# Two-layer network with RWKV, S5 and mLSTM branches between feed-forward blocks

A Trainium2 kernel in Tile, and a series of changes to it. Each change is traced through the code, then its result is given.

`run` goes through two layers, each a feed-forward block, a mixer with mLSTM, S5 and RWKV branches, a merge of the three, and a second feed-forward block. Weights and activations are split into a high and a low `float32r` part, and `mm3` sums three products in PSUM; `big` and `small` hand out four banks each. Queued background jobs compute modulation vectors and, in `s5_table`, sine and cosine tables that go to DRAM. In `rwkv` each stream `s` builds keys and transposes (`KR`, `BT`, `AM`), solves a triangular system, scans four chunks and, if it is in `outs`, normalises the result through `rsqrt`. The framework orders engines from the recorded reads and writes of each tile, and a tile waits for its first write until a slot of its tag is free.

## The inputs

The reference program's inputs, by name, type and shape:

~~~text
x: float32 [1, 256, 1024]
c: float32 [1, 1024]
ctx: float32 [1, 256, 1024]
c_ctx: float32 [1024]
ada_w: float32 [2, 1024, 9216]
ada_b: float32 [2, 9216]
ln_g: float32 [2, 3, 1024]
ln_b: float32 [2, 3, 1024]
ffn_w_gate: float32 [2, 2, 1024, 2816]
ffn_w_up: float32 [2, 2, 1024, 2816]
ffn_w_down: float32 [2, 2, 2816, 1024]
w_in: float32 [2, 1024, 6288]
conv_w: float32 [2, 3, 3, 1920]
rw_w0: float32 [2, 2, 384]
rw_w_up: float32 [2, 2, 64, 384]
rw_a0: float32 [2, 2, 384]
rw_a_up: float32 [2, 2, 64, 384]
rw_g_up: float32 [2, 128, 384]
rw_k_k: float32 [2, 384]
rw_k_a: float32 [2, 384]
rw_r_k: float32 [2, 6, 64]
rw_gn_g: float32 [2, 384]
rw_gn_b: float32 [2, 384]
s5_a_re: float32 [2, 2, 16, 64]
s5_a_im: float32 [2, 2, 16, 64]
s5_log_dt: float32 [2, 2, 16]
s5_b_re: float32 [2, 2, 16, 64, 16]
s5_b_im: float32 [2, 2, 16, 64, 16]
s5_c_re: float32 [2, 2, 16, 16, 64]
s5_c_im: float32 [2, 2, 16, 16, 64]
s5_d: float32 [2, 256]
s5_glu_w: float32 [2, 256, 256]
s5_glu_b: float32 [2, 256]
ml_gate_b: float32 [2, 2, 2, 4]
ml_norm_g: float32 [2, 384]
up_rw: float32 [2, 384, 1024]
up_s5: float32 [2, 256, 1024]
up_ml: float32 [2, 384, 1024]
br_gate_b: float32 [2, 3072]
w_out: float32 [2, 1024, 1024]
~~~

## The kernel

This version passes the check below. Parts that the changes do not touch are left out, as marked.

~~~python
import numpy as np
import concourse.bass as bass
import concourse.tile as tile
from concourse import mybir
F32 = mybir.dt.float32
F32R = mybir.dt.float32r
AF = mybir.ActivationFunctionType
OP = mybir.AluOpType
AX = mybir.AxisListType.X
PSUM = bass.MemoryType.PSUM
DRAM = bass.MemoryType.DRAM
ALPHA = 4.0 ** 0.25
LN_EPS = 1e-5
GN_EPS = 64e-5
CDEC = float(np.exp(np.float64(-0.5)))
TWO_PI = float(2 * np.pi)
TP_HI = 6.28125
PI_DN = 3.1415925
LN2 = float(np.log(2.0))
MAGIC = 12582912.0
C_ID, C_MASK, C_BLK, C_BLKM, C_ONE, C_I64, C_J64, C_SEG, C_IOTA, C_EPS = 0, 128, 256, 384, 512, 640, 704, 768, 1024, 1280
NC = 1284
PM = {}
_n = 0
for _k, _w in (("conv", 17 * 9), ("w0", 6), ("a0", 6), ("kk", 3), ("ka", 3), ("rk", 3), ("gng", 3), ("gnb", 3),
               ("are", 16), ("aim", 16), ("ldt", 16), ("glub", 2), ("s5d", 2), ("mlg", 3), ("brb", 24), ("glb", 1),
               ("lora", 768), ("gup", 384), ("b", 4 * 256), ("c", 4 * 256), ("glu", 512)):
    PM[_k] = _n
    _n += _w
NPM, NPA1 = _n, PM["b"]
NPA = 2 * 120
def constants():
    c = np.zeros((128, NC), np.float32)
    p = np.arange(128)
    c[:, C_ID:C_ID + 128] = np.eye(128)
    s, t = p[:, None] % 64, p[None, :] % 64
    c[:, C_MASK:C_MASK + 64] = (s < t)[:, :64]
# ... lines 38 to 40 left out
    c[:, C_ONE:C_ONE + 128] = 1.0 / 1024
    c[:, C_I64:C_I64 + 64] = (s[:, :1] == np.arange(64)[None])
    c[:, C_J64:C_J64 + 64] = (s[:, :1] == 63 - np.arange(64)[None])
    c[:, C_SEG:C_SEG + 256] = (np.arange(256) % 64 != 0)[None]
    c[:, C_IOTA:C_IOTA + 256] = np.arange(1, 257)[None]
    c[:, C_EPS] = LN_EPS
    c[:, C_EPS + 1] = GN_EPS
# ... lines 48 to 73 left out
    def col(a):
        return a.reshape(-1, 128).T
# ... lines 76 to 78 left out
        def put(k, a, rows=128):
            pm[l, :rows, PM[k]:PM[k] + a.shape[1]] = a
# ... lines 81 to 107 left out
class Net:
    def __init__(self, tc, I, out, dump=None):
        self.tc, self.nc, self.I, self.out = tc, tc.nc, I, out
        self.dump = dump or (lambda *a: None)
        self.bg = []
    def background(self, n):
        for _ in range(n):
            if self.bg:
                self.bg.pop(0)()
    def split(self, x, hi, lo, eng=None):
        nc = self.nc
        nc.scalar.activation(hi, x, AF.Copy)
        (eng or nc.vector).tensor_tensor(lo, x, hi.bitcast(F32), op=OP.subtract)
    def weights(self, src, shape=(8, 128), lo_eng=None):
        nc = self.nc
        n = shape[0] * shape[1]
        raw = self.wp.tile([128, 1024], F32, name="wraw", tag="wraw", bufs=3)[:, :n]
        nc.sync.dma_start(raw, src)
        hi = self.wp.tile([128, 1024], F32R, name="whi", tag="whi", bufs=2)[:, :n]
        lo = self.wp.tile([128, 1024], F32R, name="wlo", tag="wlo", bufs=2)[:, :n]
        self.split(raw, hi, lo, lo_eng)
        r = "p (k c) -> p k c"
        return hi.rearrange(r, k=shape[0]), lo.rearrange(r, k=shape[0])
    def mm3(self, out, W, X, ks, first=True, last=True):
        nc = self.nc
        wh, wl = W
        n = 3 * len(ks)
        c = 0
        for kw, kx in ks:
            for a, b in ((wh, 0), (wh, 1), (wl, 0)):
                nc.tensor.matmul(out, a[:, kw, :], X(b, kx), start=first and c == 0, stop=last and c == n - 1)
                c += 1
    def big(self, name="big"):
        return self.pp.tile([128, 512], F32, name=name, tag="big", bufs=4)
    def small(self, name="small"):
        return self.pp.tile([128, 512], F32, name=name, tag="small", bufs=4)
    def rsqrt(self, pool, out, x, eps, tag):
        nc = self.nc
        s = pool.tile([128, x.free_size()], F32, name="rs_s", tag="rsq_" + tag, bufs=1)
        if eps:
            nc.vector.tensor_scalar(x, x, eps, None, op0=OP.add)
        nc.scalar.activation(s, x, AF.Sqrt)
        nc.vector.reciprocal(out, s)
        nc.vector.tensor_tensor(s, out, out, op=OP.mult)
        nc.vector.tensor_tensor(s, s, x, op=OP.mult)
        nc.vector.tensor_scalar(s, s, -0.5, 1.5, op0=OP.mult, op1=OP.add)
        nc.vector.tensor_tensor(out, out, s, op=OP.mult)
    def ada_tile(self, pool, l, o, vecs):
        nc = self.nc
        w = pool.tile([128, 1024], F32, name="adaw", tag="adaw", bufs=3)
        nc.sync.dma_start(w, self.I["ada"][l, o])
        for v in vecs:
            junk = pool.tile([128, 1024], mybir.dt.bfloat16, name="junk", tag="junk", bufs=2)
            acc = pool.tile([128, 1], F32, name="acc", tag="acc", bufs=4)
            nc.vector.scalar_tensor_tensor(junk, w, 1.0, self.sc[:, v, :], op0=OP.mult, op1=OP.mult, accum_out=acc)
            nc.vector.tensor_tensor(self.mod[l][:, v, o:o + 1], acc, self.pa[:, l * 120 + o:l * 120 + o + 1], op=OP.add)
    def load_silu_c(self, pool):
        nc = self.nc
        self.sc = pool.tile([128, 2, 1024], F32, name="sc", tag="sc", bufs=1)
        nc.sync.dma_start(self.sc.rearrange("p v k -> p (v k)"), self.I["cv"].rearrange("v k -> (v k)").unsqueeze(0).to_broadcast([128, 2048]))
        nc.scalar.activation(self.sc, self.sc, AF.Silu)
    def m(self, l, v, j):
        return self.mod[l][:, v, 8 * j:8 * j + 8]
    def post_norm(self, pool, t, l, j, tok, nxt):
# ... lines 172 to 176 left out
        s = pool.tile([128, 512], F32, name="lns", tag="lns", bufs=2)
# ... lines 178 to 182 left out
        q = pool.tile([128, 512], F32, name="lnq", tag="lns", bufs=2)
        for k in range(8):
            nc.vector.tensor_tensor(t[:, k, a:b], t[:, k, a:b], pm[:, :n], op=OP.subtract)
            x = q if k == 0 else pool.tile([128, 512], F32, name="lnx", tag="lnx", bufs=2)
# ... lines 187 to 191 left out
        rstd = pool.tile([128, 512], F32, name="rstd", tag="rstd", bufs=1)
# ... lines 193 to 201 left out
        gs = pool.tile([128, 2, 8], F32, name="gs", tag="gs", bufs=1)
        bs = pool.tile([128, 2, 8], F32, name="bs", tag="bs", bufs=1)
        ga = pool.tile([128, 2, 8], F32, name="ga", tag="ga", bufs=1)
# ... lines 205 to 212 left out
        for k in range(8):
            nc.vector.tensor_tensor(t[:, k, a:b], t[:, k, a:b], rstd[:, :n], op=OP.mult)
            u = pool.tile([128, 512], F32, name="lnu", tag="lnx", bufs=2)
# ... lines 216 to 219 left out
            r = pool.tile([128, 512], F32, name="lnr_", tag="lnw", bufs=2)
            nc.gpsimd.tensor_scalar(r[:, a:b], t[:, k, a:b], ga[:, 0, k:k + 1], ga[:, 1, k:k + 1], op0=OP.mult, op1=OP.add)
            nc.sync.dma_start(self.res[k][:, a:b], r[:, a:b])
    def new_u(self):
        self.uh = self.up_.tile([128, 8, 512], F32R, name="uh", tag="uh", bufs=1)
        self.ul = self.up_.tile([128, 8, 512], F32R, name="ul", tag="ul", bufs=1)
        self.res = self.dp.tile([8, 128, 512], F32, name="res", tag="res", bufs=2)
    def U(self, a, b):
        uh, ul = self.uh, self.ul
        return lambda part, k: (ul if part else uh)[:, k, a:b]
    def ffn(self, pool, l, j, tok, vecs, gate, slots):
# ... lines 231 to 233 left out
        hg = pool.tile([128, 2, 8], F32, name="hg", tag="hg", bufs=1)
        t = pool.tile([128, 8, 512], F32, name="t", tag="t", bufs=1)
        done_gate = False
        U = self.U(a, b)
        for f0, f1 in ((0, 8), (8, 16), (16, 22)):
            H = {}
            for f in range(f0, f1):
# ... lines 241 to 246 left out
                s = pool.tile([128, 512], F32, name="s", tag="tmp", bufs=3)
                nc.scalar.activation(s[:, :n], pg[:, :n], AF.Silu)
                nc.vector.tensor_tensor(s[:, :n], s[:, :n], pu[:, :n], op=OP.mult)
                hh = pool.tile([128, 512], F32R, name="hh", tag="h", bufs=22)
                hl = pool.tile([128, 512], F32R, name="hl", tag="h", bufs=22)
# ... lines 252 to 261 left out
            for m in range(8):
                wd = self.weights(self.I["wd"][l, j, m][:, f0:f1, :], (nf, 128))
                py = self.big("py")
                self.mm3(py[:, :n], wd, lambda part, f: H[f][part][:, :n], [(f - f0, f) for f in range(f0, f1)])
                if f0 == 0:
                    x = pool.tile([128, 512], F32, name="rx", tag="rx", bufs=2)
                    nc.sync.dma_start(x[:, a:b], self.res[m][:, a:b])
                else:
                    x = t[:, m, :]
                for v in vecs:
# ... lines 272 to 275 left out
    def ready(self, l, j):
        return self.ada_done[l] >= 8 * j + 8
    def queue_ada(self, pool, l, o0, o1):
        for o in range(o0, o1):
            def f(o=o):
                self.ada_tile(pool, l, o, (0, 1) if l == 0 or o < 40 else (1,))
                self.ada_done[l] = o + 1
            self.bg.append(f)
    def s5_prep(self, pool, l):
        nc, tt = self.nc, self.nc.vector.tensor_tensor
        ts = nc.vector.tensor_scalar
        T = lambda n: pool.tile([128, 16], F32, name=n, tag="s5" + n, bufs=1)
        p = pool.tile([128, 48], F32, name="s5p", tag="s5p", bufs=1)
        nc.sync.dma_start(p, self.I["pm"][l][:, PM["are"]:PM["are"] + 48])
        are, aim, ldt = p[:, 0:16], p[:, 16:32], p[:, 32:48]
        dt, lr, th, k, r, rm = (T(n) for n in ("dt", "lr", "th", "k", "r", "e"))
        self.exp_small(pool, dt, ldt)
        ts(lr, are, -1e-4, None, op0=OP.min)
        tt(th, aim, dt, op=OP.mult)
        tt(rm, lr, dt, op=OP.mult)
        self.exp_small(pool, self.s5m[l], rm)
        rm = self.s5m[l]
        ts(k, th, 1 / TWO_PI, MAGIC, op0=OP.mult, op1=OP.add)
        ts(k, k, -MAGIC, None, op0=OP.add)
        c1, c2 = TP_HI, 0.0019350051879882812
        for n, c in enumerate((c1, c2, TWO_PI - c1 - c2)):
            nc.vector.scalar_tensor_tensor(r if n == 2 else th, k, -c, th, op0=OP.mult, op1=OP.add)
        f, rh, rl, sn, cs = (T(n) for n in ("f", "rh", "rl", "sn", "cs"))
        ts(f, r, 1 / TWO_PI, None, op0=OP.mult)
        ts(rh, r, 1536.0, None, op0=OP.add)
        ts(rh, rh, -1536.0, None, op0=OP.add)
        tt(rl, r, rh, op=OP.subtract)
        self.sincos(nc.vector, sn, cs, r, k)
        a, b, d, e = (T(n) for n in ("a", "b", "d", "e2"))
        tt(a, rm, cs, op=OP.mult)
        ts(a, a, -1.0, None, op0=OP.add)
        tt(b, rm, sn, op=OP.mult)
        tt(d, lr, lr, op=OP.mult)
        tt(e, aim, aim, op=OP.mult)
# ... lines 315 to 322 left out
        tt(e, a, aim, op=OP.mult)
        tt(ci, ci, e, op=OP.subtract)
        tt(ci, ci, d, op=OP.mult)
        for i in range(16):
            self.bg2.append(lambda i=i: self.s5_table(pool, l, i, f, rh, rl))
    def exp_small(self, pool, out, x):
        ts, tt = self.nc.vector.tensor_scalar, self.nc.vector.tensor_tensor
        shape = [128, x.free_size()]
        y, n, p = (pool.tile(shape, F32, name="ex" + k, bufs=1) for k in "ynp")
        i = pool.tile(shape, mybir.dt.int32, name="exi", bufs=1)
        ts(y, x, 88.0, -87.0, op0=OP.min, op1=OP.max)
        ts(n, y, 1.0 / LN2, MAGIC, op0=OP.mult, op1=OP.add)
        ts(n, n, -MAGIC, None, op0=OP.add)
        for c in (0.693359375, LN2 - 0.693359375):
            self.nc.vector.scalar_tensor_tensor(y, n, -c, y, op0=OP.mult, op1=OP.add)
        ts(p, y, 1.0 / 5040, 1.0 / 720, op0=OP.mult, op1=OP.add)
        for c in (1.0 / 120, 1.0 / 24, 1.0 / 6, 0.5, 1.0, 1.0):
            tt(p, p, y, op=OP.mult)
            ts(p, p, c, None, op0=OP.add)
        ts(n, n, 127.0, 8388608.0, op0=OP.add, op1=OP.mult)
        self.nc.vector.tensor_copy(i, n)
        tt(out, p, i.bitcast(F32), op=OP.mult)
    def sincos(self, e, sn, cs, x, t):
        A = self.nc.scalar
        e.tensor_scalar(x, x, PI_DN, -PI_DN, op0=OP.min, op1=OP.max)
        A.activation(sn, x, AF.Sin)
        A.activation(t, x, AF.Sin, scale=0.5)
        e.tensor_tensor(t, t, t, op=OP.mult)
        e.tensor_scalar(cs, t, -2.0, 1.0, op0=OP.mult, op1=OP.add)
    def s5_table(self, pool, l, i, f, rh, rl):
        nc = self.nc
        g = nc.gpsimd
        io = self.cst[:, C_IOTA:C_IOTA + 256]
        c = slice(i, i + 1)
        k, p, q, w = (pool.tile([128, 256], F32, name="tb" + n, bufs=1) for n in "kpqw")
        tab = pool.tile([128, 2, 256], F32, name="tab", tag="tab", bufs=2)
        g.tensor_scalar(k, io, f[:, c], MAGIC, op0=OP.mult, op1=OP.add)
        g.tensor_scalar(k, k, -MAGIC, 1.0, op0=OP.add, op1=OP.mult)
        g.tensor_scalar(p, io, rh[:, c], 0.0, op0=OP.mult, op1=OP.add)
        g.tensor_scalar(w, k, TP_HI, 0.0, op0=OP.mult, op1=OP.add)
        g.tensor_tensor(p, p, w, op=OP.subtract)
        g.tensor_scalar(q, io, rl[:, c], 0.0, op0=OP.mult, op1=OP.add)
        g.tensor_scalar(w, k, TWO_PI - TP_HI, 0.0, op0=OP.mult, op1=OP.add)
        g.tensor_tensor(q, q, w, op=OP.subtract)
        g.tensor_tensor(p, p, q, op=OP.add)
        self.sincos(g, tab[:, 1], tab[:, 0], p, w)
        nc.sync.dma_start(self.tabs[l][i], tab.rearrange("p a t -> p (a t)"))
    def conv(self, pool, ps, rows, w, out, streams):
        nc = self.nc
        W = lambda k: w[:rows, k:k + 1]
        z = pool.tile([128, 512], F32, name="z", tag="z", bufs=2)
        a = 256 * streams[0]
        nc.scalar.activation(z[:rows, a:], ps[:rows, a:], AF.Copy)
        nc.scalar.activation(out[:rows, a:], ps[:rows, a:], AF.Copy, scale=W(4))
        def tap(o, x, k):
            nc.vector.scalar_tensor_tensor(o, x, W(k), o, op0=OP.mult, op1=OP.add)
        if 0 in streams:
            tap(out[:rows, 1:256], z[:rows, 0:255], 3)
            tap(out[:rows, 0:255], z[:rows, 1:256], 5)
        o4 = out[:rows, 256:512].rearrange("p (r c) -> p r c", c=64)
        z4 = z[:rows, 256:512].rearrange("p (r c) -> p r c", c=64)
        for dy in (-1, 0, 1):
            for dx in (-1, 0, 1):
                if dy or dx:
                    r0, r1, c0, c1 = max(0, -dy), 4 - max(0, dy), max(0, -dx), 64 - max(0, dx)
                    tap(o4[:, r0:r1, c0:c1], z4[:, r0 + dy:r1 + dy, c0 + dx:c1 + dx], 3 * (dy + 1) + dx + 1)
    def win(self, l, i, n0=0):
        W = self.weights(self.I["win"][l, i].rearrange("p k c -> p (k c)"))
        ps = self.big("pz")
        self.mm3(ps[:, :512 - n0], W, self.U(n0, 512), [(k, k) for k in range(8)])
        return ps
    def P(self, k, n=1, o=0):
        c = PM[k] + o
        return self.pm[:, c:c + n] if c < NPA1 else self.pmb[:, c - NPA1:c - NPA1 + n]
    def mixer(self, l, pool):
        nc = self.nc
        last = l == 1
        outs = (1,) if last else (0, 1)
        self.pm = pool.tile([128, NPA1], F32, name="pm", tag="pm")
        nc.scalar.dma_start(self.pm, self.I["pm"][l][:, :NPA1])
        yrw = pool.tile([128, 3, 512], F32, name="yrw")
        ys5 = pool.tile([128, 2, 512], F32, name="ys5")
        yml = pool.tile([128, 3, 512], F32, name="yml")
        with self.tc.tile_pool(name=f"ml{l}", bufs=1) as mp:
            self.pmb = mp.tile([128, NPM - NPA1], F32, name="pmb")
            nc.scalar.dma_start(self.pmb, self.I["pm"][l][:, NPA1:])
            s5u = mp.tile([128, 2, 512], F32, name="s5u")
            qk = []
            for i in range(8):
                ps = self.win(l, 11 + i)
                nc.scalar.activation(s5u[32 * (i % 4):32 * (i % 4) + 32, i // 4, :], ps[96:128, :], AF.Copy)
                o = mp.tile([128, 512], F32, name=f"qk{i}")
                st = (1,) if last and i < 4 else (0, 1)
                self.conv(mp, ps, 96, self.P("conv", 9, 81 + 9 * i), o, st)
                a = 256 * st[0]
                nc.scalar.activation(o[:96, a:], o[:96, a:], AF.Silu)
                if i >= 4:
                    nc.vector.tensor_scalar(o[:96, a:], o[:96, a:], 96.0 ** -0.5, None, op0=OP.mult)
                qk.append(o)
            vt = mp.tile([128, 4, 4, 97], F32, name="vt")
            nc.vector.memset(vt[:, :, :, 96:97], 1.0)
            ot = mp.tile([128, 4, 384], F32, name="ot")
            for y in range(2):
                tts = range(2, 4) if last and y else range(4)
                pv = {t: self.big("pv") for t in tts}
                for kg in range(4):
                    wh, wl = self.weights(self.I["wvo"][l, y, kg].rearrange("p k c -> p (k c)"), (2, 384))
                    for t in tts:
                        c = 0
                        for k in range(2):
                            X = self.U(128 * t, 128 * t + 128)
                            for w, x in ((wh, 0), (wl, 0), (wh, 1)):
                                nc.tensor.matmul(pv[t][:, :384], X(x, 2 * kg + k), w[:, k, :], start=kg == 0 and c == 0,
                                                 stop=kg == 3 and c == 5)
                                c += 1
                for t in tts:
                    if y == 0:
                        nc.scalar.activation(vt[:, t, :, 0:96], pv[t][:, :384].rearrange("p (h c) -> p h c", h=4), AF.Copy)
                    else:
                        nc.scalar.activation(ot[:, t, :], pv[t][:, :384], AF.Sigmoid)
            pg = self.win(l, 43)
            self.mlstm(l, mp, qk, vt, ot, pg, yml, outs)
            self.s5(l, mp, s5u, ys5, outs)
        with self.tc.tile_pool(name=f"rw{l}", bufs=1) as rp:
            self.rwkv(l, rp, yrw, outs)
        return yrw, ys5, yml
    def mlstm(self, l, pool, qk, vt, ot, pg, yml, outs):
        nc = self.nc
        V, A, G, T = nc.vector, nc.scalar, nc.gpsimd, nc.tensor
        tt, ts = V.tensor_tensor, V.tensor_scalar
        ident = self.cst[:, C_ID:C_ID + 128]
        R = 36
        rows = {}
        for n in ("F", "a", "M", "bc", "iw"):
            rows[n] = pool.tile([R, 512], F32, name="g" + n)
# ... lines 458 to 461 left out
        one = pool.tile([R, 256], F32, name="gone")
# ... lines 463 to 470 left out
        m0 = pool.tile([R, 4], F32, name="m0")
        V.memset(m0, 0.0)
        rd = [slice(0, 4), slice(32, 36)]
        def seq(x, d, s):
            v = x[rd[d], 256 * s:256 * s + 256]
            return v[:, ::-1] if d else v
# ... lines 477 to 494 left out
        col = pool.tile([128, 3, 4, R], F32, name="gcol")
# ... lines 496 to 500 left out
        c0 = pool.tile([96, 2, 4, 97], F32, name="c0")
        kw = pool.tile([128, 2, 2, 4, 96], F32, name="kw", tag="kw")
# ... lines 503 to 515 left out
        for s in outs:
            hs = pool.tile([128, 2, 4, 96], F32, name="hs", tag="hs", bufs=1)
            S = slice(256 * s, 256 * s + 256)
            for h in range(4):
# ... lines 520 to 523 left out
                D = []
                for d in range(2):
# ... lines 526 to 528 left out
                    x = pool.tile([128, 2, 256], F32, name="dm", tag="dm", bufs=2)
# ... lines 530 to 546 left out
                x = pool.tile([128, 2, 2, 97], F32, name="nm", tag="nm", bufs=1)
# ... lines 548 to 557 left out
                dn = pool.tile([128, 2, 2], F32, name="dn", tag="dn", bufs=2)
# ... lines 559 to 567 left out
            mu = pool.tile([128, 8], F32, name="mu", tag="mu", bufs=1)
            V.tensor_reduce(mu, h3, axis=AX, op=OP.add)
            ts(mu, mu, 1.0 / 96, None, op0=OP.mult)
            B = lambda x: x.unsqueeze(2).to_broadcast([128, 8, 96])
            tt(h3, h3, B(mu), op=OP.subtract)
            sq = pool.tile([128, 8, 96], F32, name="hsq", tag="kw", bufs=1)
# ... lines 574 to 576 left out
            rs = pool.tile([128, 8], F32, name="hrs", tag="hrs", bufs=1)
# ... lines 578 to 584 left out
    def s5(self, l, pool, s5u, ys5, outs):
        nc = self.nc
        V, A, G, T = nc.vector, nc.scalar, nc.gpsimd, nc.tensor
# ... lines 588 to 592 left out
        bt = pool.tile([128, 2, 2, 2, 128], F32, name="bt")
        for d in range(2):
            b = self.P("b", 512, 512 * d).rearrange("p (r i c) -> p r i c", r=2, i=8)
            C = lambda x: x[:, 8 * d:8 * d + 8].unsqueeze(2).to_broadcast([128, 8, 32])
            bb = pool.tile([128, 2, 8, 32], F32, name="bb", tag="bb", bufs=1)
            tm = pool.tile([128, 8, 32], F32, name="bbt", tag="bbt", bufs=1)
# ... lines 599 to 610 left out
        cn = pool.tile([128, 1024], F32, name="cn")
# ... lines 612 to 614 left out
        for hf in range(2):
            py = self.small("s5y")
            for i4 in range(4):
                i = 4 * hf + i4
                R = slice(32 * i4, 32 * i4 + 32)
                for d in range(2):
# ... lines 621 to 623 left out
                    tab = pool.tile([128, 2, 256], F32, name="tab", tag="tab", bufs=2)
# ... lines 625 to 628 left out
                    X = lambda n: pool.tile([128, 512], F32, name=n, tag="s5x" + n, bufs=1)
# ... lines 630 to 637 left out
                    x0 = pool.tile([128, 4], F32, name="x0", tag="x0", bufs=2)
                    for s in range(2):
                        S = slice(256 * s, 256 * s + 256)
# ... lines 641 to 655 left out
                    for z, q, c in ((zr, 0, cp[:, d, 0, i]), (zi, 1, cnv[:, d, 0, i]), (zr, 1, cnv[:, d, 1, i]), (zi, 0, cnv[:, d, 1, i])):
                        x = pool.tile([128, 512], F32, name="xq", tag="xq", bufs=2)
# ... lines 658 to 660 left out
            y = pool.tile([128, 512], F32, name="s5yt", tag="s5yt", bufs=1)
# ... lines 662 to 665 left out
        for mt in range(2):
# ... lines 667 to 669 left out
            sg = pool.tile([128, 512], F32, name="glsg", tag="xq", bufs=2)
# ... lines 671 to 674 left out
    def rwkv(self, l, pool, yrw, outs):
        nc, tc = self.nc, self.tc
        V, A, G, T = nc.vector, nc.scalar, nc.gpsimd, nc.tensor
# ... lines 678 to 683 left out
        wa = pool.tile([128, 512], F32, name="wa")
        gd = pool.tile([128, 512], F32, name="gd")
        for i in range(9):
            z.append(pool.tile([128, 512], F32, name=f"rkv{i}"))
        with tc.tile_pool(name=f"rwz{l}", bufs=1) as zp:
# ... lines 689 to 695 left out
        R, K, VV = z[0:3], z[3:6], z[6:9]
        brk = pool.tile([128, 3, 128], F32, name="brk")
        ka1 = pool.tile([128, 3], F32, name="ka1")
# ... lines 699 to 704 left out
        HP = [slice(0, 64), slice(64, 128)]
        QP = [[slice(64 * p + 32 * b, 64 * p + 32 * b + 32) for b in range(2)] for p in range(2)]
        Z = pool.tile([128, 6, 64], F32, name="zz", tag="zz", bufs=2)
        V.memset(Z, 0.0)
        for s in range(2):
            full = s in outs
            S = slice(256 * s, 256 * s + 256)
            w = 128 if full else 64
            KR, BT, AM, bon = {}, {}, {}, []
            WC = pool.tile([128, 4, 6], F32, name="WC", tag="WC", bufs=2)
            yf = pool.tile([128, 24, 64], F32, name="yf", tag="yf", bufs=1)
            V.memset(yf, 0.0)
            with tc.tile_pool(name=f"rwp{l}{s}", bufs=1) as sp:
                kn = sp.tile([128, 3, 256], F32, name="kn")
                sq = sp.tile([128, 3, 256], F32, name="ksq")
                rs = sp.tile([128, 768], F32, name="krs")
# ... lines 721 to 729 left out
                nt = pool.tile([128, 32, 32], F32, name="nt", tag="nt", bufs=1)
                V.memset(nt[:, :, 24:32], 0.0)
                for d in range(2):
                    fl = (lambda x: x[:, ::-1]) if d else (lambda x: x)
                    c4 = lambda x: x.rearrange("p (c t) -> p c t", c=4)
                    for f in range(3):
                        i = 3 * d + f
                        X = lambda n: sp.tile([128, 256], F32, name=n, tag="p" + n, bufs=1)
# ... lines 738 to 745 left out
                        tt(ex, cs, sg, op=OP.subtract)
                        A.activation(ex, ex, AF.Exp, scale=-CDEC)
                        A.activation(e2, cs, AF.Exp, scale=CDEC)
                        A.activation(cs, cs, AF.Exp, scale=-CDEC)
                        kr = pool.tile([128, 4, 2, 64], F32, name="kr", tag="kr", bufs=6)
                        bk = sp.tile([128, 4, 3, 64], F32, name="bk", tag="bk", bufs=2)
                        KR[d, f] = kr
                        tt(kr[:, :, 0], c4(fl(kn[:, f])), c4(ex), op=OP.mult)
                        if full:
                            tt(kr[:, :, 1], c4(fl(R[f][:, S])), c4(cs), op=OP.mult)
                        A.activation(WC[:, :, i], cs[:, 63:256:64], AF.Copy)
                        kd = X("kd")
                        ts(kd, av, self.P("ka", 1, f), ka1[:, f:f + 1], op0=OP.mult, op1=OP.add)
                        tt(kd, kd, fl(K[f][:, S]), op=OP.mult)
                        tt(av, av, fl(kn[:, f]), op=OP.mult)
                        tt(bk[:, :, 0], c4(av), c4(e2), op=OP.mult)
                        tt(bk[:, :, 1], c4(kd), c4(e2), op=OP.mult)
                        A.activation(bk[:, :, 2], bk[:, :, 0], AF.Copy)
                        if full:
                            if d == 0:
                                b = pool.tile([128, 256], F32, name="bon", tag="bon", bufs=3)
                                tt(b, R[f][:, S], kd, op=OP.mult)
                                bon.append(b)
                            else:
                                tt(kd, fl(R[f][:, S]), kd, op=OP.mult)
                                tt(bon[f], bon[f], fl(kd), op=OP.add)
                        bt = pool.tile([128, 2, 4, 64], F32, name="btm", tag="btm", bufs=6)
                        BT[d, f] = bt
                        for p in range(2):
                            H = HP[p]
                            pA, pt = self.big("pA"), self.small("pt")
                            for c in range(4):
                                bb = bk[H, c, p:p + 2, :].rearrange("p a t -> p (a t)")
                                T.matmul(pA[:, 128 * c:128 * c + w], bb, kr[H, c].rearrange("p a t -> p (a t)")[:, :w], start=True, stop=True)
                                T.transpose(pt[:, 64 * c:64 * c + 64], bb, ident[H, H])
                            A.activation(bt[:, p].rearrange("p c t -> p (c t)"), pt[:, :256], AF.Copy)
                            am = pool.tile([128, 4, 128], F32, name="am", tag="am", bufs=12)
                            AM[d, f, p] = am
                            tt(am[:, :, :w], pA.rearrange("p (c t) -> p c t", c=4)[:, :, :w], mask[:, :, :w], op=OP.mult)
                            u = 12 * d + 4 * f
                            for b in range(2):
                                q = QP[p][b]
                                A.activation(nt[q, :, u:u + 4].rearrange("p t c -> p c t"), am[q, :, 32 * b:32 * b + 32], AF.Copy, scale=-1.0)
            with tc.tile_pool(name=f"rws{l}{s}", bufs=1) as sp:
                Q = lambda n: sp.tile([128, 32, 32], F32, name=n)
                F = lambda x: x.rearrange("p a b -> p (a b)")
# ... lines 792 to 795 left out
                for t in range(1, 32):
                    tmp = sp.tile([128, 31, 31], F32, name="sol", tag="sol", bufs=1)
# ... lines 798 to 801 left out
                for p in range(2):
                    for b in range(2):
                        A.activation(yf[QP[p][b], :, 32 * b:32 * b + 32], yd[QP[p][b], :, 0:24].rearrange("p t u -> p u t"), AF.Copy)
                zs = sp.tile([128, 24, 32], F32, name="zs", tag="zs")
                for g in range(2):
                    pz = self.small("pzz")
                    for n in range(12):
                        u = 12 * g + n
# ... lines 810 to 812 left out
                    for p in range(2):
                        A.activation(zs[QP[p][1], 12 * g:12 * g + 12, :].rearrange("p u t -> p (u t)"), pz[QP[p][1], :384], AF.Copy)
                for g in range(2):
                    pz = self.small("pzy")
                    for n in range(12):
                        u = 12 * g + n
# ... lines 819 to 823 left out
            with tc.tile_pool(name=f"rwc{l}{s}", bufs=1) as sp:
                E = [sp.tile([128, 4, 6, 64], F32, name=f"e{p}") for p in range(2)]
                for d in range(2):
                    for f in range(3):
                        v = VV[f][:, S]
                        if d:
                            v = sp.tile([128, 256], F32, name="vrev", tag="vrev", bufs=1)
# ... lines 831 to 840 left out
                ys = sp.tile([128, 4, 6, 64], F32, name="ysm")
                D2 = lambda x: x.rearrange("p i t -> p (i t)")
                tmp = wc = None
                for c in range(4):
                    if c:
                        Z = pool.tile([128, 6, 64], F32, name="zz", tag="zz", bufs=2)
# ... lines 847 to 857 left out
                    gs = sp.tile([128, 6, 64], F32, name="gsb", tag="gsb", bufs=1)
# ... lines 859 to 870 left out
                    tmp = sp.tile([128, 6, 64], F32, name="ztmp", tag="ztmp", bufs=1)
# ... lines 872 to 881 left out
                if s == 0:
                    Z = pool.tile([128, 6, 64], F32, name="zz", tag="zz", bufs=2)
# ... lines 884 to 887 left out
                yn = sp.tile([128, 3, 256], F32, name="ynr")
                sq = pool.tile([128, 3, 256], F32, name="ysq", tag="nt", bufs=1)
                rs = sp.tile([128, 768], F32, name="yrs")
                for f in range(3):
                    py = self.small("pyf")
                    for c in range(4):
                        for p in range(2):
                            o = py[HP[p], 64 * c:64 * c + 64]
                            T.matmul(o, ys[HP[p], c, f, :], cst[HP[p], C_I64:C_I64 + 64], start=True, stop=False)
                            T.matmul(o, ys[HP[p], 3 - c, 3 + f, :], cst[HP[p], C_J64:C_J64 + 64], start=False, stop=True)
                    A.activation(yn[:, f], py[:, :256], AF.Copy)
                self.dump(f"rw_y{l}{s}", yn)
                for f in range(3):
                    pm = self.small("pym")
                    T.matmul(pm[:, :256], cst[:, C_BLKM:C_BLKM + 128], yn[:, f], start=True, stop=True)
                    tt(yn[:, f], yn[:, f], pm[:, :256], op=OP.subtract)
                A.activation(sq, yn, AF.Square)
                for f in range(3):
                    pm = self.small("pyv")
                    T.matmul(pm[:, :256], cst[:, C_BLKM:C_BLKM + 128], sq[:, f], start=True, stop=True)
                    A.activation(sq[:, f], pm[:, :256], AF.Copy)
                self.rsqrt(sp, rs, sq.rearrange("p f t -> p (f t)"), GN_EPS, "yr")
                tt(yn.rearrange("p f t -> p (f t)"), yn.rearrange("p f t -> p (f t)"), rs, op=OP.mult)
                gup = self.P("gup", 384)
                for f in range(3):
                    pb, pgg = self.small("pbon"), self.small("pgg")
                    T.matmul(pb[:, :256], brk[:, f], bon[f], start=True, stop=True)
                    T.matmul(pgg[:, :256], gup[:, 128 * f:128 * f + 128], gd[:, S], start=True, stop=True)
                    ts(yn[:, f], yn[:, f], self.P("gng", 1, f), self.P("gnb", 1, f), op0=OP.mult, op1=OP.add)
                    b = sp.tile([128, 256], F32, name="bv", tag="gsb", bufs=1)
                    tt(b, VV[f][:, S], pb[:, :256], op=OP.mult)
                    tt(yn[:, f], yn[:, f], b, op=OP.add)
                    tt(yrw[:, f, S], yn[:, f], pgg[:, :256], op=OP.mult)
    def merge(self, l, pool, Y, tok, vecs):
        nc = self.nc
        yrw, ys5, yml = Y
        a, b = tok
        n = b - a
        br = []
        for q, (y, c) in enumerate(((yrw, 3), (ys5, 2), (yml, 3))):
            for k in range(c):
                h = pool.tile([128, 512], F32R, name=f"bh{q}{k}")
                o = pool.tile([128, 512], F32R, name=f"bl{q}{k}")
                self.split(y[:, k, a:b], h[:, :n], o[:, :n])
                br.append((h, o))
        ym = []
        for m in range(8):
            wu = self.weights(self.I["up"][l, m].rearrange("p k c -> p (k c)"))
            acc = pool.tile([128, 512], F32, name="macc", tag="macc", bufs=2)
            for q, ks in enumerate(((0, 1, 2), (3, 4), (5, 6, 7))):
                pg = self.win(l, 19 + 8 * q + m, a)
                sg = pool.tile([128, 512], F32, name="msg", tag="msg", bufs=2)
                nc.scalar.activation(sg[:, :n], pg[:, :n], AF.Sigmoid, bias=self.P("brb", 1, 8 * q + m))
                pu = self.big("pup")
                self.mm3(pu[:, :n], wu, lambda part, k: br[k][part][:, :n], [(k, k) for k in ks])
                if q == 0:
                    nc.vector.tensor_tensor(acc[:, :n], sg[:, :n], pu[:, :n], op=OP.mult)
                else:
                    nc.vector.tensor_tensor(sg[:, :n], sg[:, :n], pu[:, :n], op=OP.mult)
                    nc.vector.tensor_tensor(acc[:, :n], acc[:, :n], sg[:, :n], op=OP.add)
            h = pool.tile([128, 512], F32R, name=f"mh{m}")
            o = pool.tile([128, 512], F32R, name=f"mo{m}")
            self.split(acc[:, :n], h[:, :n], o[:, :n])
            ym.append((h, o))
        t = pool.tile([128, 8, 512], F32, name="t", tag="t", bufs=1)
        for m in range(8):
            wo = self.weights(self.I["wo"][l, m].rearrange("p k c -> p (k c)"))
            po = self.big("pout")
            self.mm3(po[:, :n], wo, lambda part, k: ym[k][part][:, :n], [(k, k) for k in range(8)])
            x = pool.tile([128, 512], F32, name="rx", tag="rx", bufs=2)
            nc.sync.dma_start(x[:, a:b], self.res[m][:, a:b])
            g = 40 + m
            for v in vecs:
                w = slice(v * 256, v * 256 + 256)
                nc.vector.scalar_tensor_tensor(t[:, m, w], po[:, v * 256 - a:v * 256 + 256 - a], self.mod[l][:, v, g:g + 1], x[:, w],
                                               op0=OP.mult, op1=OP.add)
        return t
    def run(self):
# ... lines 966 to 968 left out
        with tc.tile_pool(name="const", bufs=1) as cp, tc.tile_pool(name="w", bufs=1) as self.wp, \
                tc.tile_pool(name="u", bufs=1) as self.up_, tc.tile_pool(name="dram", bufs=1, space=DRAM) as self.dp, \
                tc.tile_pool(name="psum", bufs=1, space=PSUM) as self.pp:
            self.cst = cp.tile([128, NC], F32, name="cst")
            nc.scalar.dma_start(self.cst, self.I["cst"])
            self.pa = cp.tile([128, NPA], F32, name="pa")
            nc.scalar.dma_start(self.pa, self.I["pa"])
            self.mod = [cp.tile([128, 2, 72], F32, name=f"mod{l}") for l in range(2)]
            self.s5m = [cp.tile([128, 16], F32, name=f"s5m{l}") for l in range(2)]
            self.s5c = [[cp.tile([128, 16], F32, name=f"s5c{r}{l}") for r in range(2)] for l in range(2)]
            self.tabs = [self.dp.tile([16, 128, 512], F32, name=f"tabs{l}") for l in range(2)]
            FULL, LAT = (0, 512), (256, 512)
            for l in range(2):
                with tc.tile_pool(name=f"fa{l}", bufs=1) as fp:
                    self.load_silu_c(fp)
                    if l == 0:
# ... lines 985 to 988 left out
                        self.queue_ada(fp, 0, 16, 72)
                    else:
                        self.queue_ada(fp, 1, 48, 72)
                    self.s5_prep(fp, l)
                    self.bg += self.bg2
                    self.bg2 = []
                    t = self.ffn(fp, l, 0, FULL, (0, 1), 2, 2)
                    self.background(len(self.bg))
                    self.post_norm(fp, t, l, 0, FULL, (l, 3, 4, (0, 1)))
                    self.dump(f"x1_{l}", self.uh.bitcast(F32))
                with tc.tile_pool(name=f"mx{l}", bufs=1) as mp:
                    Y = self.mixer(l, mp)
                    for n, y in zip(("yrw", "ys5", "yml"), Y):
                        self.dump(f"{n}{l}", y if l == 0 else y[:, :, 256:])
                    tok, vecs = (FULL, (0, 1)) if l == 0 else (LAT, (1,))
                    with tc.tile_pool(name=f"mg{l}", bufs=1) as gp:
                        t = self.merge(l, gp, Y, tok, vecs)
                        self.post_norm(gp, t, l, 1, tok, (l, 6, 7, vecs))
                with tc.tile_pool(name=f"fb{l}", bufs=1) as fp:
# ... lines 1008 to 1011 left out
                    self.background(len(self.bg))
                    self.post_norm(fp, t, l, 2, tok, (1, 0, 1, (0, 1)) if l == 0 else None)
    def first(self, pool):
        nc = self.nc
        self.new_u()
        for k in range(8):
            x = pool.tile([128, 512], F32, name="x", tag="x", bufs=3)
            nc.sync.dma_start(x, self.I["xin"][k])
            r = pool.tile([128, 512], F32, name="xr", tag="lnw", bufs=2)
            nc.gpsimd.tensor_scalar(r, x, ALPHA, 0.0, op0=OP.mult, op1=OP.add)
            nc.sync.dma_start(self.res[k], r)
            s = pool.tile([128, 2], F32, name="sc1", tag="sc1", bufs=2)
            u = pool.tile([128, 512], F32, name="lnu", tag="lnx", bufs=2)
# ... lines 1025 to 1029 left out
_SHAPES = None
def kernel(**inputs):
    import concourse.bacc as _bacc
    from concourse.bass_utils import run_bass_kernel_spmd as _run
    arrays = {f"in_{k}_dram": v for k, v in layout(inputs).items()}
    nc = _bacc.Bacc("TRN2", target_bir_lowering=False, num_devices=1)
    I = {k[3:-5]: nc.dram_tensor(k, v.shape, mybir.dt.from_np(v.dtype), kind="ExternalInput").ap() for k, v in arrays.items()}
    out = nc.dram_tensor("out_0_dram", (128, 8, 256), F32, kind="ExternalOutput").ap()
    with tile.TileContext(nc) as tc:
        Net(tc, I, out).run()
    r = _run(nc, [arrays], core_ids=[0])
    y = r.results[0]["out_0_dram"]
    return np.ascontiguousarray(y.transpose(1, 0, 2).reshape(1024, 256).T)[None]
~~~

## The check

Each version is built for the chip and then run in the instruction-level simulator with its race detector on. The run must end, and the outputs must be finite and agree with the reference within bounds. A version can fail by a data race (a PSUM bank conflict among them), a semaphore race, a deadlock, NaN or inf, wrong values, a read of memory that it has not written, or a refusal by the build. The simulator fills memory that was never written with NaN and refuses most reads of bytes that still belong to an earlier tile. Tile gives a tile its slot at its first write; tiles of one tag take their slots in the order in which the code first writes them, while other ready work may be reordered; a deadlock over slots is found when the kernel is built.

## Change 1, to the kernel above

~~~diff
--- before.py
+++ after.py
@@ -143,7 +143,7 @@
         return self.pp.tile([128, 512], F32, name=name, tag="small", bufs=4)
     def rsqrt(self, pool, out, x, eps, tag):
         nc = self.nc
-        s = pool.tile([128, x.free_size()], F32, name="rs_s", tag="rsq_" + tag, bufs=1)
+        s = pool.tile([128, x.free_size()], F32, name="rs_s", tag=tag + "s", bufs=1)
         if eps:
             nc.vector.tensor_scalar(x, x, eps, None, op0=OP.add)
         nc.scalar.activation(s, x, AF.Sqrt)
@@ -289,11 +289,11 @@
         nc.sync.dma_start(p, self.I["pm"][l][:, PM["are"]:PM["are"] + 48])
         are, aim, ldt = p[:, 0:16], p[:, 16:32], p[:, 32:48]
         dt, lr, th, k, r, rm = (T(n) for n in ("dt", "lr", "th", "k", "r", "e"))
-        self.exp_small(pool, dt, ldt)
+        nc.scalar.activation(dt, ldt, AF.Exp)
         ts(lr, are, -1e-4, None, op0=OP.min)
         tt(th, aim, dt, op=OP.mult)
         tt(rm, lr, dt, op=OP.mult)
-        self.exp_small(pool, self.s5m[l], rm)
+        nc.scalar.activation(self.s5m[l], rm, AF.Exp)
         rm = self.s5m[l]
         ts(k, th, 1 / TWO_PI, MAGIC, op0=OP.mult, op1=OP.add)
         ts(k, k, -MAGIC, None, op0=OP.add)
@@ -914,7 +914,7 @@
                     T.matmul(pb[:, :256], brk[:, f], bon[f], start=True, stop=True)
                     T.matmul(pgg[:, :256], gup[:, 128 * f:128 * f + 128], gd[:, S], start=True, stop=True)
                     ts(yn[:, f], yn[:, f], self.P("gng", 1, f), self.P("gnb", 1, f), op0=OP.mult, op1=OP.add)
-                    b = sp.tile([128, 256], F32, name="bv", tag="gsb", bufs=1)
+                    b = sp.tile([128, 256], F32, name="bv", tag="bv", bufs=2)
                     tt(b, VV[f][:, S], pb[:, :256], op=OP.mult)
                     tt(yn[:, f], yn[:, f], b, op=OP.add)
                     tt(yrw[:, f, S], yn[:, f], pgg[:, :256], op=OP.mult)
@@ -999,7 +999,7 @@
                 with tc.tile_pool(name=f"mx{l}", bufs=1) as mp:
                     Y = self.mixer(l, mp)
                     for n, y in zip(("yrw", "ys5", "yml"), Y):
-                        self.dump(f"{n}{l}", y if l == 0 else y[:, :, 256:])
+                        self.dump(f"{n}{l}", y)
                     tok, vecs = (FULL, (0, 1)) if l == 0 else (LAT, (1,))
                     with tc.tile_pool(name=f"mg{l}", bufs=1) as gp:
                         t = self.merge(l, gp, Y, tok, vecs)
~~~

The change renames the scratch tag in `rsqrt` to `tag + "s"`, computes `dt` and `self.s5m[l]` with `AF.Exp` instead of `exp_small`, gives `bv` its own two-buffer tag, and dumps `y` whole. Two things are to be checked: whether `AF.Exp` is accurate enough for all that `dt` and `self.s5m[l]` feed, and whether `s` in `rsqrt` shares no single-buffer slot with a tile live beside it.

`dt` now comes from one ScalarE activation; `tt(th, aim, dt, op=OP.mult)` and `tt(rm, lr, dt, op=OP.mult)` read it, and `self.s5m[l]` follows from `rm`. The Trainium skill's page "ScalarE: Activation LUTs" gives `exp` at most 187 ULP over [-10, 10], about 2e-5 relative. That moves values in a run and takes no slot.

In pool `rwc{l}{s}`, opened with `bufs=1`, `rs = sp.tile([128, 768], F32, name="yrs")` has its name as its tag. `rsqrt` is called there with `"yr"`, so `s` gets `tag + "s"`, also `yrs`: two tiles, one slot. `nc.scalar.activation(s, x, AF.Sqrt)` is the first write of either, so `s` takes the slot. `nc.vector.reciprocal(out, s)` is the first write of `rs` and waits for it. `s` is last read by `nc.vector.tensor_tensor(out, out, s, op=OP.mult)`, which needs that reciprocal.

The tile `krs` in `rwp{l}{s}` is named alike and stands earlier. If its `rsqrt` call, among the lines left out, passes `"kr"`, the scratch is tagged `krs`, the circle closes there first at the same reciprocal, and the next trip's `yf`, with one slot, waits behind it. The build deadlocks.

Verdict: it deadlocks.

Result: the version deadlocked.

~~~text
DeadlockException: Deadlock detected!
Tile yf_7155 (needed by I-7156, InstMemset from kernel.py::716) is waiting for a slot of tag 'yf' (without tag= or offset=, a tile's tag is its name) of pool 'rw0' (bufs=1); all of that tag's slots are held by yf_6034.
Tile whi_8362 (needed by I-8364, InstActivation from kernel.py::119) is waiting for a slot of tag 'whi' (without tag= or offset=, a tile's tag is its name) of pool 'w' (bufs=2); all of that tag's slots are held by whi_8311, whi_8318.
Tile wraw_8458 (needed by I-8459, InstDMACopy from kernel.py::125) is waiting for a slot of tag 'wraw' (without tag= or offset=, a tile's tag is its name) of pool 'w' (bufs=3); all of that tag's slots are held by wraw_8360, wraw_8402, wraw_8451.
[cut]
~~~

## Change 2, to the kernel above

This one passes the check and is taken as given; a later change starts from it.

~~~diff
--- before.py
+++ after.py
@@ -14,9 +14,6 @@
 GN_EPS = 64e-5
 CDEC = float(np.exp(np.float64(-0.5)))
 TWO_PI = float(2 * np.pi)
-TP_HI = 6.28125
-PI_DN = 3.1415925
-LN2 = float(np.log(2.0))
 MAGIC = 12582912.0
 C_ID, C_MASK, C_BLK, C_BLKM, C_ONE, C_I64, C_J64, C_SEG, C_IOTA, C_EPS = 0, 128, 256, 384, 512, 640, 704, 768, 1024, 1280
 NC = 1284
@@ -289,23 +286,25 @@
         nc.sync.dma_start(p, self.I["pm"][l][:, PM["are"]:PM["are"] + 48])
         are, aim, ldt = p[:, 0:16], p[:, 16:32], p[:, 32:48]
         dt, lr, th, k, r, rm = (T(n) for n in ("dt", "lr", "th", "k", "r", "e"))
-        self.exp_small(pool, dt, ldt)
+        nc.scalar.activation(dt, ldt, AF.Exp)
         ts(lr, are, -1e-4, None, op0=OP.min)
         tt(th, aim, dt, op=OP.mult)
         tt(rm, lr, dt, op=OP.mult)
-        self.exp_small(pool, self.s5m[l], rm)
+        nc.scalar.activation(self.s5m[l], rm, AF.Exp)
         rm = self.s5m[l]
         ts(k, th, 1 / TWO_PI, MAGIC, op0=OP.mult, op1=OP.add)
         ts(k, k, -MAGIC, None, op0=OP.add)
-        c1, c2 = TP_HI, 0.0019350051879882812
+        c1, c2 = 6.28125, 0.0019350051879882812
         for n, c in enumerate((c1, c2, TWO_PI - c1 - c2)):
             nc.vector.scalar_tensor_tensor(r if n == 2 else th, k, -c, th, op0=OP.mult, op1=OP.add)
-        f, rh, rl, sn, cs = (T(n) for n in ("f", "rh", "rl", "sn", "cs"))
+        f, fc, kc = (T(n) for n in ("f", "fc", "kc"))
         ts(f, r, 1 / TWO_PI, None, op0=OP.mult)
-        ts(rh, r, 1536.0, None, op0=OP.add)
-        ts(rh, rh, -1536.0, None, op0=OP.add)
-        tt(rl, r, rh, op=OP.subtract)
-        self.sincos(nc.vector, sn, cs, r, k)
+        self.turn(ts, tt, f, f, k)
+        ts(fc, f, 0.25, None, op0=OP.add)
+        self.turn(ts, tt, fc, fc, kc)
+        sn, cs = T("sn"), T("cs")
+        nc.scalar.activation(sn, f, AF.Sin, scale=6.283185)
+        nc.scalar.activation(cs, fc, AF.Sin, scale=6.283185)
         a, b, d, e = (T(n) for n in ("a", "b", "d", "e2"))
         tt(a, rm, cs, op=OP.mult)
         ts(a, a, -1.0, None, op0=OP.add)
@@ -324,48 +323,26 @@
         tt(ci, ci, e, op=OP.subtract)
         tt(ci, ci, d, op=OP.mult)
         for i in range(16):
-            self.bg2.append(lambda i=i: self.s5_table(pool, l, i, f, rh, rl))
-    def exp_small(self, pool, out, x):
-        ts, tt = self.nc.vector.tensor_scalar, self.nc.vector.tensor_tensor
-        shape = [128, x.free_size()]
-        y, n, p = (pool.tile(shape, F32, name="ex" + k, bufs=1) for k in "ynp")
-        i = pool.tile(shape, mybir.dt.int32, name="exi", bufs=1)
-        ts(y, x, 88.0, -87.0, op0=OP.min, op1=OP.max)
-        ts(n, y, 1.0 / LN2, MAGIC, op0=OP.mult, op1=OP.add)
-        ts(n, n, -MAGIC, None, op0=OP.add)
-        for c in (0.693359375, LN2 - 0.693359375):
-            self.nc.vector.scalar_tensor_tensor(y, n, -c, y, op0=OP.mult, op1=OP.add)
-        ts(p, y, 1.0 / 5040, 1.0 / 720, op0=OP.mult, op1=OP.add)
-        for c in (1.0 / 120, 1.0 / 24, 1.0 / 6, 0.5, 1.0, 1.0):
-            tt(p, p, y, op=OP.mult)
-            ts(p, p, c, None, op0=OP.add)
-        ts(n, n, 127.0, 8388608.0, op0=OP.add, op1=OP.mult)
-        self.nc.vector.tensor_copy(i, n)
-        tt(out, p, i.bitcast(F32), op=OP.mult)
-    def sincos(self, e, sn, cs, x, t):
-        A = self.nc.scalar
-        e.tensor_scalar(x, x, PI_DN, -PI_DN, op0=OP.min, op1=OP.max)
-        A.activation(sn, x, AF.Sin)
-        A.activation(t, x, AF.Sin, scale=0.5)
-        e.tensor_tensor(t, t, t, op=OP.mult)
-        e.tensor_scalar(cs, t, -2.0, 1.0, op0=OP.mult, op1=OP.add)
-    def s5_table(self, pool, l, i, f, rh, rl):
+            self.bg2.append(lambda i=i: self.s5_table(pool, l, i, f))
+    def turn(self, ts, tt, out, x, k):
+        ts(k, x, MAGIC, None, op0=OP.add)
+        ts(k, k, -MAGIC, None, op0=OP.add)
+        tt(out, x, k, op=OP.subtract)
+    def s5_table(self, pool, l, i, f):
         nc = self.nc
         g = nc.gpsimd
         io = self.cst[:, C_IOTA:C_IOTA + 256]
-        c = slice(i, i + 1)
-        k, p, q, w = (pool.tile([128, 256], F32, name="tb" + n, bufs=1) for n in "kpqw")
+        X = lambda n: pool.tile([128, 256], F32, name=n, tag="tb" + n, bufs=1)
+        x, k = X("x"), X("k")
         tab = pool.tile([128, 2, 256], F32, name="tab", tag="tab", bufs=2)
-        g.tensor_scalar(k, io, f[:, c], MAGIC, op0=OP.mult, op1=OP.add)
-        g.tensor_scalar(k, k, -MAGIC, 1.0, op0=OP.add, op1=OP.mult)
-        g.tensor_scalar(p, io, rh[:, c], 0.0, op0=OP.mult, op1=OP.add)
-        g.tensor_scalar(w, k, TP_HI, 0.0, op0=OP.mult, op1=OP.add)
-        g.tensor_tensor(p, p, w, op=OP.subtract)
-        g.tensor_scalar(q, io, rl[:, c], 0.0, op0=OP.mult, op1=OP.add)
-        g.tensor_scalar(w, k, TWO_PI - TP_HI, 0.0, op0=OP.mult, op1=OP.add)
-        g.tensor_tensor(q, q, w, op=OP.subtract)
-        g.tensor_tensor(p, p, q, op=OP.add)
-        self.sincos(g, tab[:, 1], tab[:, 0], p, w)
+        g.tensor_scalar(x, io, f[:, i:i + 1], 0.0, op0=OP.mult, op1=OP.add)
+        for n in (1, 0):
+            if n == 0:
+                g.tensor_scalar(x, io, f[:, i:i + 1], 0.25, op0=OP.mult, op1=OP.add)
+            g.tensor_scalar(k, x, 1.0, MAGIC, op0=OP.mult, op1=OP.add)
+            g.tensor_scalar(k, k, -MAGIC, 1.0, op0=OP.add, op1=OP.mult)
+            g.tensor_tensor(tab[:, n], x, k, op=OP.subtract)
+            nc.scalar.activation(tab[:, n], tab[:, n], AF.Sin, scale=6.283185)
         nc.sync.dma_start(self.tabs[l][i], tab.rearrange("p a t -> p (a t)"))
     def conv(self, pool, ps, rows, w, out, streams):
         nc = self.nc
~~~

## Change 3, on top of change 2

~~~diff
--- before.py
+++ after.py
@@ -748,9 +748,10 @@
                                 tt(bon[f], bon[f], fl(kd), op=OP.add)
                         bt = pool.tile([128, 2, 4, 64], F32, name="btm", tag="btm", bufs=6)
                         BT[d, f] = bt
+                        pt = self.small("pt")
                         for p in range(2):
                             H = HP[p]
-                            pA, pt = self.big("pA"), self.small("pt")
+                            pA = self.big("pA")
                             for c in range(4):
                                 bb = bk[H, c, p:p + 2, :].rearrange("p a t -> p (a t)")
                                 T.matmul(pA[:, 128 * c:128 * c + w], bb, kr[H, c].rearrange("p a t -> p (a t)")[:, :w], start=True, stop=True)
@@ -976,7 +977,7 @@
                 with tc.tile_pool(name=f"mx{l}", bufs=1) as mp:
                     Y = self.mixer(l, mp)
                     for n, y in zip(("yrw", "ys5", "yml"), Y):
-                        self.dump(f"{n}{l}", y if l == 0 else y[:, :, 256:])
+                        self.dump(f"{n}{l}", y)
                     tok, vecs = (FULL, (0, 1)) if l == 0 else (LAT, (1,))
                     with tc.tile_pool(name=f"mg{l}", bufs=1) as gp:
                         t = self.merge(l, gp, Y, tok, vecs)
~~~

The change allocates `pt` once per `d` and `f`, so that both passes over `p` use its first 256 columns, and passes `y` whole to `self.dump`. Two things are to be checked: whether the second pass's transposes into `pt` wait until the first pass's copy into `bt[:, 0]` has read it, and whether `self.dump` reads no unwritten columns of `y` in the checked run.

`pt` is one `small` tile, `[128, 512]` in fp32. In pass 0 four transposes write `pt[:, 64 * c:64 * c + 64]`, columns 0 to 255, and `A.activation(bt[:, p].rearrange("p c t -> p (c t)"), pt[:, :256], AF.Copy)` reads exactly those. Pass 1 writes the same 256 columns. The framework records every access to a tile, so a TensorE write that follows a ScalarE read of the same columns gets a wait on that read. The copy into `bt[:, 0]` is complete before the first transpose of pass 1, and the copy into `bt[:, 1]` waits for all four new ones. Neither pass takes a further `small` tile, so `pt` holds one of four slots until its second copy.

`kernel` calls `Net(tc, I, out).run()` without a `dump`, so `self.dump = dump or (lambda *a: None)` keeps the empty function. Calling it with the whole of `y` issues no instruction. The reader of `y` is `merge`, through `y[:, k, a:b]`, which in layer 1 covers columns 256 to 511, the stream in `outs`.

Verdict: it passes the check.

Result: the version passed the check.

## Change 4, to the kernel above

~~~diff
--- before.py
+++ after.py
@@ -353,19 +353,17 @@
         nc = self.nc
         g = nc.gpsimd
         io = self.cst[:, C_IOTA:C_IOTA + 256]
-        c = slice(i, i + 1)
-        k, p, q, w = (pool.tile([128, 256], F32, name="tb" + n, bufs=1) for n in "kpqw")
+        X = lambda n: pool.tile([128, 256], F32, name=n, tag="tb" + n, bufs=1)
+        x, k = X("x"), X("k")
         tab = pool.tile([128, 2, 256], F32, name="tab", tag="tab", bufs=2)
-        g.tensor_scalar(k, io, f[:, c], MAGIC, op0=OP.mult, op1=OP.add)
-        g.tensor_scalar(k, k, -MAGIC, 1.0, op0=OP.add, op1=OP.mult)
-        g.tensor_scalar(p, io, rh[:, c], 0.0, op0=OP.mult, op1=OP.add)
-        g.tensor_scalar(w, k, TP_HI, 0.0, op0=OP.mult, op1=OP.add)
-        g.tensor_tensor(p, p, w, op=OP.subtract)
-        g.tensor_scalar(q, io, rl[:, c], 0.0, op0=OP.mult, op1=OP.add)
-        g.tensor_scalar(w, k, TWO_PI - TP_HI, 0.0, op0=OP.mult, op1=OP.add)
-        g.tensor_tensor(q, q, w, op=OP.subtract)
-        g.tensor_tensor(p, p, q, op=OP.add)
-        self.sincos(g, tab[:, 1], tab[:, 0], p, w)
+        g.tensor_scalar(x, io, f[:, i:i + 1], 0.0, op0=OP.mult, op1=OP.add)
+        for n in (1, 0):
+            if n == 0:
+                g.tensor_scalar(x, io, f[:, i:i + 1], 0.25, op0=OP.mult, op1=OP.add)
+            g.tensor_scalar(k, x, 1.0, MAGIC, op0=OP.mult, op1=OP.add)
+            g.tensor_scalar(k, k, -MAGIC, 1.0, op0=OP.add, op1=OP.mult)
+            g.tensor_tensor(tab[:, n], x, k, op=OP.subtract)
+            nc.scalar.activation(tab[:, n], tab[:, n], AF.Sin, scale=6.283185)
         nc.sync.dma_start(self.tabs[l][i], tab.rearrange("p a t -> p (a t)"))
     def conv(self, pool, ps, rows, w, out, streams):
         nc = self.nc
@@ -771,9 +769,10 @@
                                 tt(bon[f], bon[f], fl(kd), op=OP.add)
                         bt = pool.tile([128, 2, 4, 64], F32, name="btm", tag="btm", bufs=6)
                         BT[d, f] = bt
+                        pt = self.small("pt")
                         for p in range(2):
                             H = HP[p]
-                            pA, pt = self.big("pA"), self.small("pt")
+                            pA = self.big("pA")
                             for c in range(4):
                                 bb = bk[H, c, p:p + 2, :].rearrange("p a t -> p (a t)")
                                 T.matmul(pA[:, 128 * c:128 * c + w], bb, kr[H, c].rearrange("p a t -> p (a t)")[:, :w], start=True, stop=True)
~~~

The change rewrites `s5_table` to reduce `io` times `f` in turns before a scaled `AF.Sin`, and allocates `pt` once for both passes over `p`. Two things are to be checked: whether the second pass's transposes into `pt` wait for the first pass's copy into `bt[:, 0]`, and whether the angles left in `tab` are accurate and within the range of `AF.Sin`.

Both passes write `pt[:, 64 * c:64 * c + 64]` with `c` from 0 to 3, so pass 1 overwrites the 256 columns that pass 0 filled. Between them stands the ScalarE copy of `pt[:, :256]` into `bt[:, 0]`. Because `pt` is now one tile, its access history holds that read, and the framework makes each transpose of pass 1 wait for it. The second copy in turn waits for those transposes and fills `bt[:, 1]`. The tile occupies one `small` slot of four for the two passes.

`k` in `s5_prep` is the nearest whole number of turns in `th`, so `r` lies within about pi and `f` within about half a turn. `io` times `f` stays near 128 at most. Rounding there, plus the error of `f` times 256, is under 2^-14 turn, below 4e-4 radian. The `MAGIC` pair rounds `x` to a whole number, the subtraction is exact, and `tab[:, n]` lies within 0.5. Scaled by 6.283185 it is at most 3.1415925, equal to `PI_DN` and below pi; the 0.25 turns the sine into the cosine for `tab[:, 0]`.

Verdict: it passes the check.

Result: the version passed the check.

## Change 5, on top of change 3

~~~diff
--- before.py
+++ after.py
@@ -764,6 +764,7 @@
                             for b in range(2):
                                 q = QP[p][b]
                                 A.activation(nt[q, :, u:u + 4].rearrange("p t c -> p c t"), am[q, :, 32 * b:32 * b + 32], AF.Copy, scale=-1.0)
+                        A.activation(bt.rearrange("p a c t -> p (a c t)"), pt, AF.Copy)
             with tc.tile_pool(name=f"rws{l}{s}", bufs=1) as sp:
                 Q = lambda n: sp.tile([128, 32, 32], F32, name=n)
                 F = lambda x: x.rearrange("p a b -> p (a b)")
~~~

The change adds, after the loop over `p`, one activation that copies all 512 columns of `pt` over the whole of `bt`. Two things are to be checked: whether each half of `bt` ends with the transposes of its own `p`, and whether every column of `pt` that the added copy reads has been written.

Inside the loop `A.activation(bt[:, p].rearrange("p c t -> p (c t)"), pt[:, :256], AF.Copy)` leaves the transposes of each `p` in its own half of `bt`. `pt` itself ends with only the second set, since both passes write `pt[:, 64 * c:64 * c + 64]`. The added line copies column to column, with `bt` flattened as 256a + 64c + t, so columns 0 to 255 put the transposes of `p = 1` over `bt[:, 0]`. That is a fault of values, on a chip too.

With `c` from 0 to 3 the transposes reach columns 0 to 255, the first 1 KiB of the 2 KiB bank. Columns 256 to 511 of this `pt` are never written. The four banks of tag `small` pass from tile to tile, and `s5`, with `py = self.small("s5y")`, takes slots of that tag before `rwkv`. Where an earlier tile wrote the bank's upper half, that half still belongs to the last such tile when the added copy reads all 512 columns of `pt`. The simulator refuses the read at that activation, before any wrong half of `bt` can reach a compared output.

Verdict: it reads memory that it has not written, or goes out of bounds.

Result: the version read memory that it had not written, or went out of bounds.

~~~text
RuntimeError: Attempt to read data for psum tensor pt_6001 (id: 189) accessed memory that's potentially conflicting with
  - pglu_5443 (line 140, 
~~~

## Change 6, on top of change 3

~~~diff
--- before.py
+++ after.py
@@ -140,7 +140,7 @@
         return self.pp.tile([128, 512], F32, name=name, tag="small", bufs=4)
     def rsqrt(self, pool, out, x, eps, tag):
         nc = self.nc
-        s = pool.tile([128, x.free_size()], F32, name="rs_s", tag="rsq_" + tag, bufs=1)
+        s = pool.tile([128, x.free_size()], F32, name="rs_s", tag=tag + "s", bufs=1)
         if eps:
             nc.vector.tensor_scalar(x, x, eps, None, op0=OP.add)
         nc.scalar.activation(s, x, AF.Sqrt)
@@ -755,8 +755,7 @@
                             for c in range(4):
                                 bb = bk[H, c, p:p + 2, :].rearrange("p a t -> p (a t)")
                                 T.matmul(pA[:, 128 * c:128 * c + w], bb, kr[H, c].rearrange("p a t -> p (a t)")[:, :w], start=True, stop=True)
-                                T.transpose(pt[:, 64 * c:64 * c + 64], bb, ident[H, H])
-                            A.activation(bt[:, p].rearrange("p c t -> p (c t)"), pt[:, :256], AF.Copy)
+                                T.transpose(pt[:, 256 * p + 64 * c:256 * p + 64 * c + 64], bb, ident[H, H])
                             am = pool.tile([128, 4, 128], F32, name="am", tag="am", bufs=12)
                             AM[d, f, p] = am
                             tt(am[:, :, :w], pA.rearrange("p (c t) -> p c t", c=4)[:, :, :w], mask[:, :, :w], op=OP.mult)
@@ -764,6 +763,7 @@
                             for b in range(2):
                                 q = QP[p][b]
                                 A.activation(nt[q, :, u:u + 4].rearrange("p t c -> p c t"), am[q, :, 32 * b:32 * b + 32], AF.Copy, scale=-1.0)
+                        A.activation(bt.rearrange("p a c t -> p (a c t)"), pt, AF.Copy)
             with tc.tile_pool(name=f"rws{l}{s}", bufs=1) as sp:
                 Q = lambda n: sp.tile([128, 32, 32], F32, name=n)
                 F = lambda x: x.rearrange("p a b -> p (a b)")
@@ -977,7 +977,7 @@
                 with tc.tile_pool(name=f"mx{l}", bufs=1) as mp:
                     Y = self.mixer(l, mp)
                     for n, y in zip(("yrw", "ys5", "yml"), Y):
-                        self.dump(f"{n}{l}", y)
+                        self.dump(f"{n}{l}", y if l == 0 else y[:, :, 256:])
                     tok, vecs = (FULL, (0, 1)) if l == 0 else (LAT, (1,))
                     with tc.tile_pool(name=f"mg{l}", bufs=1) as gp:
                         t = self.merge(l, gp, Y, tok, vecs)
~~~

The change places each pass's transposes in its own half of `pt`, copies `pt` to `bt` once after the loop, renames the scratch tag in `rsqrt` to `tag + "s"`, and restores the sliced dump. Two things are to be checked: whether the single copy finds all 512 columns of `pt` written in `bt`'s order, and whether `s` in `rsqrt` shares no single-buffer slot with a tile live beside it.

Pass `p` writes `pt[:, 256 * p + 64 * c:256 * p + 64 * c + 64]`: eight transposes of 64 columns, 512 in all, each column once. `bt` flattened has the same index, 256a + 64c + t, and the copy after the loop reads all eight writes. The Trainium skill's page "PSUM — Partial Sum Buffer" states that a starting matmul clears a bank's status bits and not its data, so the starts of the second pass do not clear the first half. So the single copy finds all 512 columns of `pt` written, in `bt`'s order.

`rs = sp.tile([128, 768], F32, name="yrs")` stands in a pool with `bufs=1` under its name as tag. `rsqrt`, called with `"yr"`, now tags its scratch `yrs` too. The scratch is written first, by `nc.scalar.activation(s, x, AF.Sqrt)`, and takes the only slot. `nc.vector.reciprocal(out, s)` must give `rs` its slot, yet `s` frees it only after `nc.vector.tensor_tensor(out, out, s, op=OP.mult)`, which follows the reciprocal and reads its result.

`krs` in the earlier pool `rwp{l}{s}` has the same form; if its `rsqrt` call, among the lines left out, passes `"kr"`, the scratch is tagged `krs` and the circle closes there sooner, with `yf`'s one slot still held. The build deadlocks.

Verdict: it deadlocks.

Result: the version deadlocked.

~~~text
DeadlockException: Deadlock detected!
Tile yf_7048 (needed by I-7049, InstMemset from kernel.py::693) is waiting for a slot of tag 'yf' (without tag= or offset=, a tile's tag is its name) of pool 'rw0' (bufs=1); all of that tag's slots are held by yf_5939.
Tile whi_8243 (needed by I-8245, InstActivation from kernel.py::116) is waiting for a slot of tag 'whi' (without tag= or offset=, a tile's tag is its name) of pool 'w' (bufs=2); all of that tag's slots are held by whi_8192, whi_8199.
Tile wraw_8339 (needed by I-8340, InstDMACopy from kernel.py::122) is waiting for a slot of tag 'wraw' (without tag= or offset=, a tile's tag is its name) of pool 'w' (bufs=3); all of that tag's slots are held by wraw_8241, wraw_8283, wraw_8332.
[cut]
~~~
